# A change to a kernel

A Trainium2 kernel in Tile. Each change is traced through the code before it is run; then its result is given, and at the end why.

## The inputs

From the reference program:

~~~python
D_MODEL = 2048
BATCH = 1
SEQ = 256
DEPTH = 1
MLA_HEADS = 8
MLA_NOPE = 128
MLA_ROPE = 64
MLA_QK = MLA_NOPE + MLA_ROPE
MLA_V = 128
Q_LORA = 512
KV_LORA = 256
ROPE_THETA = 10000.0
Q_BLOCK = 128
ML_HEADS = 8
ML_DQK = 128
ML_DV = 128
ML_CONV = 4
ML_CHUNK = 64
F_BIAS_LO = 3.0
F_BIAS_HI = 6.0
MLA_W = MLA_HEADS * MLA_V
ML_W = ML_HEADS * ML_DV
N_GROUPS = 4
EXP_PER_GROUP = 8
N_EXPERTS = N_GROUPS * EXP_PER_GROUP
TOP_K = 2
D_FF_EXPERT = 512
EPS = 1e-6
IN_SIZES = (Q_LORA, KV_LORA, MLA_ROPE, 2 * ML_HEADS * ML_DQK, ML_HEADS * ML_DV, ML_W, ML_HEADS, ML_HEADS, D_MODEL, D_MODEL)
IN_COLS = Q_LORA + KV_LORA + MLA_ROPE + 2 * ML_HEADS * ML_DQK + ML_HEADS * ML_DV + ML_W + 2 * ML_HEADS + 2 * D_MODEL
kernel_name = "hybrid_mla_mlstm_hmoe_adaln"
~~~

The reference program's inputs, by name, type and shape:

~~~text
x: float32 [1, 256, 2048]
c: float32 [1, 2048]
positions: int32 [1, 256]
w_ada: float32 [1, 2048, 12288]
b_ada: float32 [1, 12288]
norm_mix_g: float32 [1, 2048]
w_in: float32 [1, 2048, 9040]
q_a_norm_g: float32 [1, 512]
w_uq: float32 [1, 512, 1536]
kv_a_norm_g: float32 [1, 256]
w_ukv: float32 [1, 256, 2048]
q_norm_g: float32 [1, 192]
k_norm_g: float32 [1, 192]
conv_w: float32 [1, 4, 2048]
conv_b: float32 [1, 2048]
b_mlstm_gates: float32 [1, 2, 8]
mlstm_norm_g: float32 [1, 1024]
w_proj_a: float32 [1, 1024, 2048]
w_proj_b: float32 [1, 1024, 2048]
w_out: float32 [1, 2048, 2048]
norm_ffn_g: float32 [1, 2048]
w_group: float32 [1, 2048, 4]
b_group: float32 [1, 4]
w_router: float32 [1, 2048, 32]
b_router: float32 [1, 32]
w_gate_e: float32 [1, 32, 2048, 512]
w_up_e: float32 [1, 32, 2048, 512]
w_down_e: float32 [1, 32, 512, 2048]
~~~

## The kernel

This version passes the check below. Parts that the changes do not touch are left out, as marked.

~~~python
from contextlib import ExitStack
import numpy as np
import concourse.bass as bass
import concourse.tile as tile
from concourse import mybir
from concourse._compat import with_exitstack
F32 = mybir.dt.float32
F32R = mybir.dt.float32r
I32 = mybir.dt.int32
U32 = mybir.dt.uint32
AF = mybir.ActivationFunctionType
ALU = mybir.AluOpType
AX = mybir.AxisListType
PSUM = bass.MemoryType.PSUM
P = 128
T = 256
D = 2048
KT = D // P
H = 8
EPS = 1e-6
# ... lines 21 to 41 stand in the diff
ADA_SKIP = 12
HEAD_N = 7 + HEAD_QK
WHOLE = 8
def _slots(*spec):
    out, n = {}, 0
    for name, w in spec:
        out[name] = slice(n, n + w)
        n += w
    return out, n
COLS, NCOLS = _slots(("b_ada", 96), ("mix_g", 16), ("qa_g", 4), ("kva_g", 2), ("qn_g", 1), ("qr_g", 1), ("kn_g", 1),
                     ("kr_g", 1), ("conv_w", 64), ("conv_b", 16), ("ml_g", 8), ("ffn_g", 16), ("gate_b", 16),
                     ("route_b", 36), ("inv", 1), ("cond", 16))
CONST, NCONST = _slots(("ident", 128), ("ustrict", 128), ("iota1", 128), ("giota", 32), ("eiota", 32),
                       ("ltmask", 32), ("static", 32), ("ecol", 1), ("scol", 1))
MASKS, NMASKS = _slots(("causal", 128), ("mask_st", 384), ("upper", 256), ("rot", 128), ("dup", 128), ("sel8", 64), ("sel2", 8))
DENSE = 0
HEAVY = [("dense", 0)]
LIGHT = [("stack", r, 4) for r in (3, 7, 11)] + [("stack", 1, 2)] + [("stack", r, 4) for r in (15, 19, 23)]
LAST = ("stack", 27, 4)
@with_exitstack
# ... lines 62 to 68 stand in the diff
    big = ctx.enter_context(tc.tile_pool(name="big", bufs=9))
    w4 = ctx.enter_context(tc.tile_pool(name="w4", bufs=W4))
    gx = ctx.enter_context(tc.tile_pool(name="gx", bufs=8))
    def bank(name):
# ... lines 73 to 78 stand in the diff
        return x.rearrange("p a t -> p (a t)")
    def by2(x):
        return x.rearrange("p (a t) -> p a t", t=T)
    xs = keep.tile([P, KT, T], F32, name="xs")
    cols = keep.tile([P, NCOLS], F32, name="cols")
    const = keep.tile([P, NCONST], F32, name="const")
    mod = keep.tile([P, 96], F32, name="mod")
    gs = keep.tile([P, 2, KT], F32, name="gs")
# ... lines 87 to 96 left out
    def con(name, a=0, b=None, p1=P):
        s = CONST[name]
        return const[:p1, s.start + a:(s.stop if b is None else s.start + b)]
    ident = con("ident")
    crow = u8("crow")
    nc.sync.dma_start(crow[0:1], c)
    for i in range(2):
        nc.sync.dma_start(xs[:, 8 * i:8 * i + 8], xT[:, 8 * i:8 * i + 8])
# ... lines 105 to 107 left out
    cond = u8("cond")
    for i in range(4):
        s = slice(i * 512, (i + 1) * 512)
        b = bank("cb")
        pe.matmul(b, ones[0:1], crow[0:1, s], start=True, stop=True)
        act.activation(cond[:, s], b, AF.Silu)
    pool.memset(lg, NEG)
    vec.tensor_scalar(bada1, col("b_ada", 0, 96), 1.0, None, op0=ALU.add)
    def ada(i):
        raw = u8("raw")
        nc.sync.dma_start(raw, w_ada[i])
        vec.scalar_tensor_tensor(raw, raw, 1.0, cond, op0=ALU.mult, op1=ALU.mult, accum_out=mod[:, i:i + 1])
    def ada_bias(a, b):
        vec.tensor_tensor(mod[:, a:b], mod[:, a:b], col("b_ada", a, b - a), op=ALU.add)
    def ada_gain(which, k0, k1, base, g):
        s = slice(base + k0, base + k1)
        if k1 - k0 == 1:
            vec.tensor_scalar(gs[:, which, k0:k1], mod[:, s], bada1[:, s], col(g, k0), op0=ALU.add, op1=ALU.mult)
        else:
            vec.tensor_tensor(gs[:, which, k0:k1], mod[:, s], bada1[:, s], op=ALU.add)
            vec.tensor_tensor(gs[:, which, k0:k1], gs[:, which, k0:k1], col(g, k0, k1 - k0), op=ALU.mult)
# ... lines 129 to 134 stand in the diff
    masks = a1.tile([P, NMASKS], F32, name="masks")
    def msk(name, a=0, b=None, p1=P):
        s = MASKS[name]
        return masks[:p1, s.start + a:(s.stop if b is None else s.start + b)]
# ... lines 139 to 145 stand in the diff
        return by2(t2(name, dt))
    def split(raw):
        n = raw.shape[-1]
        both = w8("whl", F32R)
        hi, lo = both[:, :n], both[:, 1024:1024 + n]
        keep = tc.keep_in_program_order if pinned else lambda x: x
        keep(act.activation(hi, raw, AF.Copy))
        keep(vec.tensor_tensor(lo, raw, hi.bitcast(F32), op=ALU.subtract))
        return hi, lo
    pinned = []
    def split_act(src, name, make=None):
        hi, lo = [make(name + x, "tx" + x, F32R) if make else pair(name + x, F32R) for x in "hl"]
        act.activation(hi, src, AF.Copy)
        vec.tensor_tensor(lo, src, hi.bitcast(F32), op=ALU.subtract)
        return hi, lo
    def mm3(out, wh, wl, xh, xl, first, last):
        pe.matmul(out, wh, xh, start=first, stop=False)
        pe.matmul(out, wh, xl, start=False, stop=False)
        pe.matmul(out, wl, xh, start=False, stop=last)
    ssum = bank("ssum")
    for i in range(8):
        sq = pair("sq")
        act.activation(sq, xs[:, 2 * i:2 * i + 2], AF.Square)
        for j in range(2):
            pe.matmul(ssum[:, :T], ones, sq[:, j], start=i + j == 0, stop=i + j == 8)
    rstd = t2("rstd")
    rsqrt(rstd[:, :T], ssum[:, :T], D)
    hh = [u8("hh", F32R).rearrange("p (k t) -> p k t", t=T) for _ in range(2)]
    hl = [u8("hl", F32R).rearrange("p (k t) -> p k t", t=T) for _ in range(2)]
# ... lines 175 to 179 left out
    ada_done = {47: lambda: ada_bias(32, 48), 79: lambda: ada_gain(1, 0, KT, 64, "ffn_g"),
                63: lambda: ada_bias(48, 64), 95: lambda: ada_bias(80, 96)}
    side, pend = [], []
    ticks, headless = [0], [False, 0]
    def step():
        while side:
            try:
                next(side[0])
                return
            except StopIteration:
                side.pop(0)
    def tick():
# ... lines 192 to 195 left out
        if headless[1] > ADA_SKIP and rest_ada and (ticks[0] * ADA_NUM) // ADA_DEN > ((ticks[0] - 1) * ADA_NUM) // ADA_DEN:
            i = rest_ada.pop(0)
            ada(i)
            ada_done.get(i, lambda: None)()
    def emit():
        w, fn, after = pend.pop(0)
# ... lines 202 to 205 left out
    def push(raw, fn, after=None):
        pend.append((split(raw), fn, after))
        if len(pend) > 1:
            emit()
    def flush():
        while pend:
            emit()
    def load(src):
        raw = u8("raw")
        nc.sync.dma_start(raw, src)
        return raw
    def push_block(raw, out, kt, xh, xl, after=None):
        for h in range(kt // 8):
            def fn(wh, wl, h=h):
                for k in range(8):
                    n = h * 8 + k
                    s = slice(k * P, (k + 1) * P)
                    mm3(out, wh[:, s], wl[:, s], xh(n), xl(n), n == 0, n == kt - 1)
            push(raw[:, h * 1024:(h + 1) * 1024], fn, after if h == kt // 8 - 1 else None)
    def evac(src, name, gain=None):
        t = t2(name)
        if gain:
            act.activation(t, src, AF.Identity, scale=col(gain))
        else:
            act.activation(t, src, AF.Copy)
        return by2(t)
    def square(src):
        t = t2("sq")
        act.activation(t, src, AF.Square)
        return by2(t)
    hb = [bank("hb") for _ in range((HEAD_N + 1) // 2)]
    hblk = [hb[i // 2][:, (i % 2) * T:(i % 2 + 1) * T] for i in range(HEAD_N)]
    part = {}
    def half_pair(src, half, after):
        raw = load(src[half])
        b = bank("hp")
        for i in range(2):
            push_block(raw[:, i * 1024:(i + 1) * 1024], b[:, i * T:(i + 1) * T], 8, lambda k: hhk(k + 8 * half),
                       lambda k: hlk(k + 8 * half), (lambda: after(b)) if i else None)
    def v_half(nh, half, after):
        vb = [bank("vb") for _ in range(2)]
        for g in range(2):
            raw = load(w_mlv[nh, 2 * half + g])
            for q in range(2):
                def fn(wh, wl, n0=g * 4 + q * 2):
                    for j in range(2):
                        n = n0 + j
                        k = n + 8 * half
                        ns = slice(j * 512, j * 512 + 512)
                        for tt in range(2):
                            ts = slice(tt * P, (tt + 1) * P)
                            pe.matmul(vb[tt], hhk(k)[:, ts], wh[:, ns], start=n == 0, stop=False)
                            pe.matmul(vb[tt], hlk(k)[:, ts], wh[:, ns], start=False, stop=False)
                            pe.matmul(vb[tt], hhk(k)[:, ts], wl[:, ns], start=False, stop=n == 7)
                push(raw[:, q * 1024:(q + 1) * 1024], fn, (lambda: after(vb)) if g == 1 and q == 1 else None)
            yield
    def keep_part(*keys):
        def after(bs):
            for key, b in zip(keys, bs if isinstance(bs, list) else [bs]):
                part[key] = t2("part") if key[0] == "qk" else tx("part", "txl")[:, :512]
                act.activation(part[key], b, AF.Copy)
        return after
    def add_part(*keys, then=None):
        def after(bs):
            for key, b in zip(keys, bs if isinstance(bs, list) else [bs]):
                vec.tensor_tensor(part[key], b, part[key], op=ALU.add)
            if then:
                then()
        return after
    def first_halves():
        for i in range(6):
            half_pair(w_half[i], 0, keep_part(("qk", i)))
            yield
        for nh in range(2):
            yield from v_half(nh, 0, keep_part(("v", nh, 0), ("v", nh, 1)))
# ... lines 281 to 283 left out
    trig = t2("trig")
    cs, sn = trig[:, :T], trig[:, T:]
    def rope_tables():
        pi = a2.tile([P, T], I32, name="pi", tag="t2")
        nc.sync.dma_start(pi, pos.to_broadcast([P, T]))
        pf = t2("pf")
# ... lines 290 to 292 left out
        kq, uq = t2("kq"), t2("uq")
# ... lines 294 to 302 left out
    cq, sqc, ckv, nar, qk = [], [], [], [], [None] * 8
    def conv(i, src):
        if qk[i // 2] is None:
            qk[i // 2] = pairx("qk", "txh")
        t = qk[i // 2]
        y = t[:, i % 2]
        act.activation(y, src, AF.Identity, bias=col("conv_b", i), scale=col("conv_w", 48 + i))
        for s in (1, 2, 3):
            vec.scalar_tensor_tensor(y[:, s:], src[:, :T - s], col("conv_w", 16 * (3 - s) + i), y[:, s:],
# ... lines 312 to 314 left out
    def head_out():
        cq.extend(evac(hb[i], "cq") for i in range(2))
        ckv.append(evac(hb[2], "ckv"))
        nar.append(t2("nar"))
        act.activation(nar[0][:, :T], hblk[6], AF.Copy)
        sqc.extend(square(hb[i]) for i in range(3))
        yield
        tc.keep_in_program_order(act.activation(trig, trig, AF.Sin))
# ... lines 323 to 345 left out
        for i, (src, g, rr) in enumerate(((cq[0], "qa_g", r[:, :T]), (cq[1], "qa_g", r[:, :T]), (ckv[0], "kva_g", r[:, T:]))):
# ... lines 347 to 352 left out
    vv, kro = [], []
# ... lines 354 to 381 left out
        if which not in stat:
# ... lines 383 to 396 left out
    def q_gemm():
        for ch in (2, 0, 1):
            raw = load(w_uq[ch])
            for half in range(2):
                b = bank("qb")
                def fn(wh, wl, b=b):
                    for j in range(2):
                        for k in range(4):
                            s = slice(j * 512 + k * P, j * 512 + (k + 1) * P)
                            xh, xl = cn[k // 2]
# ... lines 407 to 417 left out
    def k_rope():
# ... lines 419 to 423 left out
        kro.append(None)
        kro.append(kd[:, T:])
# ... lines 426 to 429 left out
    def qk_scale():
        rqf = rq.rearrange("p a h -> p (a h)")
        act.activation(rqf, stat["q"][:, 0:16], AF.Sqrt, bias=epsc, scale=1.0 / 192)
        row = a2.tile([8, T], F32, name="rrow", tag="t2")
        act.activation(row, stat["k"][:8, :T], AF.Sqrt, bias=epsc[:8], scale=1.0 / 192)
        vec.reciprocal(rqf, rqf)
        vec.tensor_scalar(rqf, rqf, SC, None, op0=ALU.mult)
        vec.reciprocal(row, row)
        yield
        act.activation(sel2, msk("sel2", p1=40), AF.Copy)
# ... lines 440 to 452 left out
    def kv_gemm():
        xh, xl = cn[2]
        raw = load(w_ukv[0])
        for half in range(2):
            bs = [bank("kb") for _ in range(2)]
            def fn(wh, wl, bs=bs):
                for i in range(4):
                    for k in range(2):
                        s = slice(i * 256 + k * P, i * 256 + (k + 1) * P)
                        mm3(bs[i // 2][:, (i % 2) * T:(i % 2 + 1) * T], wh[:, s], wl[:, s], xh[:, k], xl[:, k], k == 0, k == 1)
            def after(bs=bs, half=half):
                for i in range(2):
                    s = square(bs[i])
                    kn[2 * half + i] = evac(bs[i], "kn", "kn_g")
                    side.append(head_stat("k", 2 * half + i, s, kro[1]))
            push(raw[:, half * 1024:(half + 1) * 1024], fn, after)
        raw = load(w_ukv[1])
        for nh in range(2):
            vb = [bank("vb") for _ in range(2)]
            def fn(wh, wl, vb=vb):
                for k in range(2):
                    ns = slice(k * 512, k * 512 + 512)
                    for tt in range(2):
                        ts = slice(tt * P, (tt + 1) * P)
                        pe.matmul(vb[tt], xh[:, k, ts], wh[:, ns], start=k == 0, stop=False)
                        pe.matmul(vb[tt], xl[:, k, ts], wh[:, ns], start=False, stop=False)
                        pe.matmul(vb[tt], xh[:, k, ts], wl[:, ns], start=False, stop=k == 1)
# ... lines 480 to 486 stand in the diff
            push(raw[:, nh * 1024:(nh + 1) * 1024], fn, after)
    def vslice(v, st, h):
        return v[h // 4][st][:, (h % 4) * P:(h % 4 + 1) * P]
    oT = [None] * 4
    def score(out, h, ts, ns):
        pr = h // 2
        pe.matmul(out, qn[pr][:, h % 2, ts], kn[pr][:, h % 2, ns], start=True, stop=False)
        pe.matmul(out, qr[pr // 2][:, pr % 2, ts], kr[pr][:, h % 2, ns], start=False, stop=True)
    def softmax(s, h0, nh, w, tt):
        sv = s.rearrange("p (h w) -> p h w", w=w)
        mx = a1.tile([P, 8], F32, name="mx", bufs=4)
        vec.tensor_reduce(mx[:, :nh], sv, axis=AX.X, op=ALU.max)
        vec.scalar_tensor_tensor(mx[:, :nh], mx[:, :nh], -1.0, rq[:, tt, h0:h0 + nh], op0=ALU.mult, op1=ALU.mult)
        for h in range(nh):
            act.activation(sv[:, h], sv[:, h], AF.Exp, bias=mx[:, h:h + 1], scale=rq[:, tt, h0 + h:h0 + h + 1],
                           accum_out=mx[:, 4 + h:5 + h])
        vec.reciprocal(mx[:, 4:4 + nh], mx[:, 4:4 + nh])
        vec.tensor_tensor(sv, sv, mx[:, 4:4 + nh, None].to_broadcast([P, nh, w]), op=ALU.mult)
        return sv
    def attend():
        for quad in range(2):
            sb = bank("sb")
            for i in range(4):
                score(sb[:, i * P:(i + 1) * P], quad * 4 + i, slice(0, P), slice(0, P))
            s = t2("sm")
            vec.tensor_tensor(s.rearrange("p (h w) -> p h w", w=P), sb.rearrange("p (h w) -> p h w", w=P),
                              msk("causal")[:, None, :].to_broadcast([P, 4, P]), op=ALU.add)
# ... lines 514 to 516 left out
            for pr in range(2):
                hp = quad * 2 + pr
                sb = bank("sb")
                for i in range(2):
                    score(sb[:, i * T:(i + 1) * T], hp * 2 + i, slice(P, T), slice(0, T))
                s = t2("sm")
                sv, bv = by2(s), by2(sb)
                act.activation(sv[:, :, 0:P], bv[:, :, 0:P], AF.Copy)
                vec.tensor_tensor(sv[:, :, P:T], bv[:, :, P:T], msk("causal")[:, None, :].to_broadcast([P, 2, P]), op=ALU.add)
                p1.append(softmax(s, hp * 2, 2, T, 1))
                yield
            yield
            for pr in range(2):
                hp = quad * 2 + pr
                pts = []
                for i in range(2):
# ... lines 533 to 536 left out
                    pt = t2("pt")
                    act.activation(pt[:, :384], pb[:, :384], AF.Copy)
                    pts.append(pt)
# ... lines 540 to 550 left out
        for nh in range(2):
# ... lines 552 to 556 left out
    def ml_gates():
        li = a1.tile([P, 2, 8], F32, name="li")
        lf = a1.tile([P, 6, 16], F32, name="lf")
        gb = bank("gb")
# ... lines 561 to 563 left out
        gv = gb.rearrange("p (a c) -> p a c", c=P)
# ... lines 565 to 572 left out
        vec.tensor_scalar(u, e, 1.0, None, op0=ALU.add)
# ... lines 574 to 576 left out
        vec.tensor_tensor(d, d, u, op=ALU.mult)
        vec.tensor_tensor(l, l, d, op=ALU.subtract)
        vec.tensor_scalar(f, f, 0.0, None, op0=ALU.min)
        vec.tensor_tensor(nlf, l, f, op=ALU.subtract)
# ... lines 581 to 598 left out
        sc = [a2.tile([8, 384], F32, name=f"sc{i}", tag="t2") for i in range(2)]
# ... lines 600 to 619 left out
    def ml_heads():
        acol, m = ml["acol"], ml["m"]
        db = bank("db")
        for h in range(H):
# ... lines 624 to 630 left out
            dd = t2("dd")
# ... lines 632 to 647 left out
        dn = a2.tile([8, T], F32, name="dn", tag="t2")
# ... lines 649 to 651 left out
        dn = split_rows(dn)
# ... lines 653 to 677 left out
    def wide_gemm(srcs, name, xh, xl, after):
        bs = [bank(name) for _ in range(2)]
        last = 4 * len(srcs) - 1
        for g, src in enumerate(srcs):
            raw = load(src)
            for q in range(2):
# ... lines 684 to 691 left out
                push(raw[:, q * 1024:(q + 1) * 1024], fn, (lambda: after(bs)) if 4 * g + 2 * q + 1 == last else None)
    firsts, n_first = first_halves(), 0
    for k in range(KT):
        ada(16 + k)
        ada(k)
        raw = u8("raw")[:, :HEAD_N * P]
        nc.sync.dma_start(raw, w_head[k])
# ... lines 699 to 702 left out
        if k == KT - 1:
# ... lines 704 to 706 left out
        hp = t2("hp")
        vec.scalar_tensor_tensor(hp[:, :T], xs[:, k], gs[:, 0, k:k + 1], rstd[:, :T], op0=ALU.mult, op1=ALU.mult)
        if k < WHOLE:
            h = hp[:, T:]
            act.activation(h, hp[:, :T], AF.Identity, bias=mod[:, k:k + 1])
            for j in range(HEAD_N):
                pe.matmul(hblk[j], raw[:, j * P:(j + 1) * P], h, start=k == 0 and j % 2 == 0, stop=False)
            act.activation(hhk(k), h, AF.Copy)
            vec.tensor_tensor(hlk(k), h, hhk(k).bitcast(F32), op=ALU.subtract)
# ... lines 716 to 718 left out
        act.activation(hhk(k), hp[:, :T], AF.Identity, bias=mod[:, k:k + 1])
        vec.scalar_tensor_tensor(hlk(k), hp[:, :T], mod[:, k:k + 1], hhk(k).bitcast(F32), op0=ALU.add, op1=ALU.subtract)
        for j0, j1 in ((0, 6), (6, HEAD_N)):
            def fn(wh, wl, j0=j0, j1=j1, k=k):
                for j in range(j0, j1):
                    s = slice((j - j0) * P, (j - j0 + 1) * P)
                    mm3(hblk[j], wh[:, s], wl[:, s], hhk(k), hlk(k), k == 0 and j % 2 == 0,
                        k == KT - 1 and (j % 2 == 1 or j == HEAD_N - 1))
            push(raw[:, j0 * P:j1 * P], fn, after_head if k == KT - 1 and j1 == HEAD_N else None)
        while n_first < 14 * (k - 7) // 8:
            next(firsts)
            n_first += 1
    for _ in firsts:
        pass
    for i in range(6):
        half_pair(w_half[i], 1, add_part(("qk", i), then=lambda i=i: side.append(conv_pair(i))))
# ... lines 735 to 738 left out
    side += [qk_scale(), ml_gates(), attend()]
    def gate_out(pr):
        def then():
            so[pr] = part["o", pr]
            act.activation(so[pr], so[pr], AF.Sigmoid)
        return add_part(("o", pr), then=then)
    for pr in range(4):
        half_pair(w_half[6 + pr], 1, gate_out(pr))
    flush()
    side.append(ml_heads())
    mixed, gated, mxs = [None] * 4, [None] * 4, [None] * 8
# ... lines 750 to 756 stand in the diff
    def turn_over(nh):
        for j in range(2):
            b = bank("mt")
            for i in range(2):
                for tt in range(2):
                    o = i * T + tt * P
                    pe.transpose(b[:, o:o + P], gated[nh][tt][:, (2 * j + i) * P:(2 * j + i + 1) * P], ident)
            mxs[2 * nh + j] = split_act(by2(b), "mx")
    def proj(i):
        nh = i % 4
        src, w = (oT, w_pa) if i < 4 else (hm, w_pb)
        def after(bs):
            store = mixed if i < 4 else gated
            for tt in range(2):
                t = store[nh][tt]
                vec.tensor_tensor(t, bs[tt], t, op=ALU.mult)
                if i >= 4:
                    vec.tensor_tensor(t, t, mixed[nh][tt], op=ALU.add)
            if i >= 4:
                turn_over(nh)
        if nh == 0:
            while src[3] is None:
                step()
        wide_gemm([w[nh, g] for g in range(2)], "pjb", pick(src, 0), pick(src, 1), after)
    for i in range(8 + GATE_AHEAD):
        if i < 8:
            gate(i)
        if i >= GATE_AHEAD:
            proj(i - GATE_AHEAD)
    def slab(e, w, ch):
        return w[bass.ds(e, 1), ch].rearrange("a p k -> p (a k)")
    def expert_slab(r, w, ch):
# ... lines 789 to 820 stand in the diff
            else:
                cw = bank("cw")
                pe.matmul(cw[:, :T], sel_w(), weights(), start=True, stop=True)
                wt = s2("wt")
                act.activation(wt[:, :T], cw[:, :T], AF.Copy)
            for f in range(4):
                g, dst = gb[f][:, :T], at[f // 2][:, (f % 2) * T:(f % 2 + 1) * T]
                bc = bias[:, 4 * u + f:4 * u + f + 1]
                y = wt[:, T:] if u else dst
                act.activation(bc, gb[f][:, T:T + 1], AF.Copy)
                vec.tensor_tensor(y, g, rstd2, op=ALU.mult)
                if u == 0:
                    act.activation(dst, y, AF.Silu, bias=bc)
# ... lines 834 to 866 stand in the diff
    nc.scalar.dma_start(wr, w_rt)
    accs = t2("accs")
# ... lines 869 to 887 stand in the diff
    for n in range(KT):
        b = bank("wo")
        def after(b=b, n=n):
            vec.scalar_tensor_tensor(xs[:, n], b[:, :T], mod[:, 32 + n:33 + n], xs[:, n], op0=ALU.mult, op1=ALU.add)
            sq = t2("sq") if n else accs
# ... lines 893 to 917 stand in the diff
    rsqrt(rstd2, sb2[:, :T], D)
# ... lines 919 to 925 stand in the diff
    vec.tensor_scalar(lsb, lsb, lcol, None, op0=ALU.add)
    tb = bank("tb")
    for tt in range(2):
        for i, x in ((0, lsb), (2, rstd2[:36])):
# ... lines 930 to 966 stand in the diff
            for tt in range(2):
                for i in range(4):
                    pe.transpose(rb[tt][:, i * P:(i + 1) * P], xs[:, 4 * q + i, tt * P:(tt + 1) * P], ident)
            s = slice(q * 512, (q + 1) * 512)
            keep = tc.keep_in_program_order if pinned else lambda x: x
            keep(act.activation(xr[0][:, s], rb[0], AF.Copy))
            keep(vec.tensor_copy(xr[1][:, s], rb[1]))
            yield
    R = {}
    def router():
        tv = tb[:, 0:T].rearrange("p (a c) -> p a c", c=P)
        rb = col("route_b", 0, 36)
        vec.tensor_tensor(lg[:, :, 0:4], tv[:, :, 0:4], rb[:, None, 0:4].to_broadcast([P, 2, 4]), op=ALU.add)
        vec.tensor_tensor(lg[:, :, 8:40], tv[:, :, 4:36], rb[:, None, 4:36].to_broadcast([P, 2, 32]), op=ALU.add)
        rcol = small("rcol", [P, 2])
        act.activation(rcol, tb[:, T:].rearrange("p (a c) -> p a c", c=P)[:, :, 0], AF.Copy)
        R["rcol"] = rcol
        work = s2("work")
        parts, n = [], 0
        for shape in ((2, 2, 32), (2, 32), (2, 32), (2, 32), (2, 2, 8), (2, 2, 8), (2, 8), (2, 8)):
            w = int(np.prod(shape))
            pat = "p (a b c) -> p a b c" if len(shape) == 3 else "p (a b) -> p a b"
            parts.append(work[:, n:n + w].rearrange(pat, **dict(zip("abc", shape))))
# ... lines 990 to 1015 left out
        rank = small("rank", [32, 1])
        perm = small("perm", [32, 32])
# ... lines 1018 to 1020 left out
        vec.scalar_tensor_tensor(rk[:, 32:64], cnt[:, 0:32], cnt[:, 32:33], rk[:, 0:32], op0=ALU.is_gt, op1=ALU.add,
                                 accum_out=rank)
        vec.tensor_scalar(perm, con("eiota", p1=32), rank, None, op0=ALU.is_equal)
# ... lines 1024 to 1055 left out
        qT = small("qT", [32, 2, T])
# ... lines 1057 to 1069 left out
        R.update(qs=qs, qT=qT, perm=perm)
# ... lines 1071 to 1074 left out
        vec.tensor_scalar(cap, rank, 3.0, 32.0, op0=ALU.is_lt, op1=ALU.mult)
# ... lines 1076 to 1089 left out
        R.update(spill=spill, permo=permo)
        yield
    reg = {}
    def expert(r):
        if r not in reg:
            reg[r] = nc.sync.value_load(R["order"][0:1, r:r + 1], min_val=0, max_val=NE - 1)
        return reg[r]
    routed = {}
    def used(r):
        if r not in routed:
            routed[r] = nc.sync.value_load(R["order"][0:1, 32 + r:33 + r], min_val=0, max_val=2 * T) != 0
        return routed[r]
    def store(i):
        nc.sync.dma_start(outT[:, 4 * i:4 * i + 4], xs[:, 4 * i:4 * i + 4])
    def accumulate(d, src):
        vec.scalar_tensor_tensor(xs[:, d], src, mod[:, 80 + d:81 + d], xs[:, d], op0=ALU.mult, op1=ALU.add)
    def prep(r0, E):
        C = P // E
        qs = R["qs"]
        G = s2("G")
        gt = [G[:, tt * P:(tt + 1) * P] for tt in range(2)]
        gw = [G[:, T + tt * P:T + (tt + 1) * P] for tt in range(2)]
        for tt in range(2):
            g3 = gt[tt].rearrange("p (e s) -> p e s", e=E)
            vec.tensor_tensor(g3, qs[:, 0, tt, r0:r0 + E, None].to_broadcast([P, E, C]),
                              con("iota1", 0, C)[:, None, :].to_broadcast([P, E, C]), op=ALU.is_equal)
            vec.tensor_tensor(gw[tt].rearrange("p (e s) -> p e s", e=E), g3,
                              qs[:, 1, tt, r0:r0 + E, None].to_broadcast([P, E, C]), op=ALU.mult)
            vec.tensor_scalar(gt[tt], gt[tt], R["rcol"][:, tt:tt + 1], None, op0=ALU.mult)
        cb = bank("cb")
        for tt in range(2):
            pe.transpose(cb[:, tt * P:(tt + 1) * P], gw[tt], ident)
        gT = s2("gT", F32R)
        wc = mo.tile([P, 1], F32, name="wc", bufs=3)
        vec.tensor_reduce(wc, cb[:, :T], axis=AX.X, op=ALU.add)
        vec.tensor_scalar(gT[:, :T], cb[:, :T], 0.0, None, op0=ALU.is_gt)
        xg = u8("xg")
        for q in range(4):
            b = bank("xb")
            for i in range(4):
                k = 4 * q + i
                for tt in range(2):
                    pe.matmul(b[:, i * P:(i + 1) * P], xr[tt][:, k * P:(k + 1) * P], gt[tt], start=tt == 0, stop=tt == 1)
            dst = xg[:, q * 512:(q + 1) * 512]
            for i in range(4):
                k, ks = 4 * q + i, slice(i * P, (i + 1) * P)
                if i % 2:
                    vec.tensor_scalar(dst[:, ks], b[:, ks], gs[:, 1, k:k + 1], mod[:, 48 + k:49 + k], op0=ALU.mult, op1=ALU.add)
                else:
                    act.activation(dst[:, ks], b[:, ks], AF.Identity, bias=mod[:, 48 + k:49 + k], scale=gs[:, 1, k:k + 1])
        return xg, gT, wc
    pre = {}
    def together(calls):
        head = calls[-1]()
        with tc.issue_after(head.ins):
            for call in calls[:-1]:
                call()
    def stack(r0, E, last):
        C = P // E
        xg, gT, wc = pre[r0]
        ranks = range(r0, r0 + E)
        gu = [bank("gu") for _ in range(2)]
        def packed(out, x, k, ws, cut, first, stop):
            def one(j):
                return lambda: pe.matmul(out[j * C:(j + 1) * C, :], x[:, k * P + j * C:k * P + (j + 1) * C], ws[j][:, cut],
                                         start=first, stop=stop)
            return [one(j) for j in range(E)]
        for m in range(8):
            ch = 4 * (m % 2) + m // 2
            u, k0 = ch // 4, 4 * (ch % 4)
            ws = [fetch_used(expert_slab(n, w_gu, ch), n) for n in ranks]
            calls = []
            for i in range(4):
                k = k0 + i
                calls.append(packed(gu[u], xg, k, ws, slice(i * 512, (i + 1) * 512), k == 0, k == KT - 1))
# ... lines 1165 to 1169 left out
        s = s2("s")
        act.activation(s, gu[0], AF.Silu)
        vec.scalar_tensor_tensor(s, gu[1], wc, s, op0=ALU.mult, op1=ALU.mult)
# ... lines 1173 to 1176 left out
        aT = s2("aT")
        act.activation(aT, ab, AF.Copy)
        def finish(ch, yb, parts=1):
            yh, yl = s2("yh", F32R), s2("yl", F32R)
            for i in range(parts):
                s = slice(i * 512 // parts, (i + 1) * 512 // parts)
                act.activation(yh[:, s], yb[:, s], AF.Copy)
                vec.tensor_tensor(yl[:, s], yb[:, s], yh[:, s].bitcast(F32), op=ALU.subtract)
            return ch, yh, yl
        def combine(ch, yh, yl):
            for pr in range(2):
                ob = bank("ob")
                for i in range(2):
                    ds_ = slice((2 * pr + i) * P, (2 * pr + i + 1) * P)
                    o = ob[:, i * T:(i + 1) * T]
                    pe.matmul(o, yh[:, ds_], gT[:, :T], start=True, stop=False)
                    pe.matmul(o, yl[:, ds_], gT[:, :T], start=False, stop=True)
                for i in range(2):
                    accumulate(4 * ch + 2 * pr + i, ob[:, i * T:(i + 1) * T])
# ... lines 1196 to 1202 stand in the diff
            together(calls[0])
            for group in calls[1:3]:
                for call in group:
                    call()
            if final:
                for n, slot in zip(ranks, ws):
                    nc.sync.dma_start(slot[:, 3 * 512:], expert_slab(n, w_dn, ch)[:, 3 * 512:], cond=used(n))
                combine(*done)
                done = None
# ... lines 1212 to 1215 left out
            if done:
                combine(*done)
            done = finish(ch, yb, 2 if final else 1)
            if final:
                assert streams[0] is None
                for i in range(3):
                    store(i)
            yield E
        combine(*done)
        if last:
            store(3)
    route, tiles = router(), x1_rows()
    for what in FIRST:
# ... lines 1229 to 1235 stand in the diff
        pass
    pinned.clear()
# ... lines 1238 to 1244 stand in the diff
        for i in range(-1 if gen else 0, len(units)):
            if i >= 0:
                if not ready(units[i]):
                    pre[units[i][1]] = prep(*units[i][1:])
                gen = unit(units[i])
            for what in gen:
                if what != "act":
                    yield what
                else:
                    if i + 1 < len(units) and not ready(units[i + 1]):
                        pre[units[i + 1][1]] = prep(*units[i + 1][1:])
                    yield "act"
# ... lines 1257 to 1264 stand in the diff
            i = 1 - i
        got = next(streams[i], None)
        if got == "act":
# ... lines 1268 to 1279 stand in the diff
            for _ in stream([LAST]):
                pass
            for k in range(4):
                store(k)
        n_spill = nc.values_load(R["spill"][0:1, 32:33], min_val=0, max_val=NE - 1)
        with tc.For_i(0, n_spill, 1) as i:
# ... lines 1286 to 1299 stand in the diff
_TWO_PI = 2.0 * np.pi
C1 = 6.28125
C2 = float(np.float32(np.floor((_TWO_PI - C1) * 2.0 ** 21) / 2.0 ** 21))
C3 = float(np.float32(_TWO_PI - C1 - C2))
def _constants():
    k = np.zeros((P, NCONST), np.float32)
    m = np.zeros((P, NMASKS), np.float32)
# ... lines 1307 to 1332 left out
    st = np.where(e == DENSE, -1.0e6, 0.0)
# ... lines 1334 to 1337 left out
def _layout(v):
# ... lines 1339 to 1347 left out
    part = [w_in[:, o[i]:o[i + 1]] for i in range(10)]
    cq, ckv, kpe, mqk, mlv, mlo, mi, mf, ga, gb = part
    gap = np.zeros((D, 24), w_in.dtype)
    head = np.concatenate([cq, ckv, kpe, mi, gap, mf, gap, mqk[:, :P * HEAD_QK]], 1).reshape(KT, P, HEAD_N * P)
# ... lines 1352 to 1365 left out
    gu = np.concatenate([f("w_gate_e")[0], f("w_up_e")[0]], 2)
    gu = gu.reshape(NE, 4, 4, P, 2, 512).transpose(0, 4, 1, 3, 2, 5).reshape(NE, 8, P, 2048)
    dn = f("w_down_e")[0].reshape(NE, 4, P, 4, 512).transpose(0, 3, 2, 1, 4).reshape(NE, 4, P, 2048)
# ... lines 1369 to 1409 left out
def kernel(**inputs):
# ... lines 1411 to 1413 left out
    arrays, args = {}, []
    for name, a in _layout(inputs).items():
        a = np.ascontiguousarray(a)
        arrays[f"in_{name}_dram"] = a
        args.append(nc.dram_tensor(f"in_{name}_dram", a.shape, mybir.dt.from_np(a.dtype), kind="ExternalInput").ap())
    args.append(nc.dram_tensor("out_0_dram", (P, KT, T), F32, kind="ExternalOutput").ap())
# ... lines 1420 to 1424 left out
~~~

## The check

Each version is built for the chip and then run in the instruction-level simulator with its race detector on. The run must end, and the outputs must be finite and agree with the reference within bounds. A version can fail by a data race, a semaphore race, a deadlock, NaN or inf, wrong values, a read of memory that it has not written, or a refusal by the build. The simulator fills memory that was never written with NaN and refuses most reads of bytes that still belong to an earlier tile. Tile gives a tile its slot at its first write; tiles of one tag take their slots in the order in which the code first writes them, while other ready work may be reordered; a deadlock over slots is found when the kernel is built. The race detector takes semaphore waits and drains, with what follows from them, as order. Queue order serves between TensorE's matmuls and transposes, except in the row-tile case below; on another engine it does not order a compute instruction's write after an earlier compute instruction's read, whatever the distance. It also counts as data races, when nothing orders them, two engines on one PSUM bank and 32-partition quadrant, reads included; two matmuls from different row tiles of one tiling mode into one bank and quadrant; and two Pool instructions in which different Q7 cores both read or both write the same 16 partitions, the cores being counted from each operand's start partition. A wait on an engine's compute instruction covers its earlier compute instructions. Most reads of SBUF or PSUM bytes last written under another tensor's name are refused, padding included.

## Change 1, to the kernel above

~~~diff
--- before.py
+++ after.py
@@ -21,21 +21,16 @@
 NE = 32
 NEG = -1.0e30
 HEAD_QK = 4
-A2_BUFS = 25
+A2_BUFS = 21
 B2 = 10
-SKIP = [0, 1]
-BIG2 = 4
-FIRST_RING = 6
+SKIP = [1, 2]
+BIG2 = 3
+FOR_XG = (0, 7)
 EARLY = (1, 1)
-AHEAD2 = 6
-AHEAD_B = 2
-TURN0 = 0
+BEFORE = 6
 FIRST = "prrrtrtrtrtr"
-HTURN = [1, 1]
 HEAVY_SHARE = 0.2
 W4 = 3
-AHEAD = 6
-AH0 = 0
 ADA_NUM = 2.9
 ADA_DEN = 7
 GATE_AHEAD = 4
@@ -62,7 +57,17 @@
 def decoder_layer_kernel(ctx, tc, xT, c, pos, cols_d, const_d, mask_d, w_ada, w_head, w_half, w_blk, w_mlv, w_pa, w_pb, w_out,
                          w_uq, w_ukv, w_rt, w_gu, w_dn, outT):
     nc = tc.nc
-    act, vec, pe, pool = nc.scalar, nc.vector, nc.tensor, nc.gpsimd
+    act, vec, pool = nc.scalar, nc.vector, nc.gpsimd
+    in_order = []
+    class pe:
+        @staticmethod
+        def matmul(*args, **kw):
+            ins = nc.tensor.matmul(*args, **kw)
+            return tc.keep_in_program_order(ins) if in_order else ins
+        @staticmethod
+        def transpose(*args, **kw):
+            ins = nc.tensor.transpose(*args, **kw)
+            return tc.keep_in_program_order(ins) if in_order else ins
     ctx.enter_context(tc.manual_schedule(engines={mybir.EngineType.SP}))
     keep = ctx.enter_context(tc.tile_pool(name="keep", bufs=1))
     psum = ctx.enter_context(tc.tile_pool(name="psum", bufs=8, space=PSUM))
@@ -73,6 +78,9 @@
         return psum.tile([P, 512], F32, name=name, tag="bank")
     def u8(name, dt=F32):
         return big.tile([P, 2048], dt, name=name, tag="u8")
+    def v8(name, dt=F32):
+        return late[0].tile([P, 2048], dt, name=name, tag="u8b")
+    late = []
     def w8(name, dt=F32):
         return w4.tile([P, 2048], dt, name=name, tag="w8")
     def flat(x):
@@ -129,6 +137,9 @@
     def rsqrt(out, ssum, n):
         act.activation(out, ssum, AF.Ln, bias=epsc, scale=1.0 / n)
         act.activation(out, out, AF.Exp, scale=-0.5)
+    heads = ExitStack()
+    gl = heads.enter_context(tc.tile_pool(name="gl", bufs=8, side="right"))
+    gv = heads.enter_context(tc.tile_pool(name="gv", bufs=4, side="right"))
     phase_a = ExitStack()
     a1 = phase_a.enter_context(tc.tile_pool(name="a1", bufs=1))
     a2 = phase_a.enter_context(tc.tile_pool(name="a2", bufs=A2_BUFS))
@@ -139,7 +150,7 @@
     def t2(name, dt=F32):
         return a2.tile([P, 512], dt, name=name, tag="t2")
     def tx(name, which, dt=F32):
-        return gx.tile([P, 516], dt, name=name, tag=which)
+        return (gl if which == "txl" else gx).tile([P, 516], dt, name=name, tag=which)
     def pairx(name, which, dt=F32):
         return by2(tx(name, which, dt)[:, :512])
     def pair(name, dt=F32):
@@ -480,7 +491,7 @@
             def after(vb=vb):
                 row = []
                 for tt in range(2):
-                    v = t2("vv")
+                    v = gv.tile([P, 512], F32, name="vv", tag="vv")
                     act.activation(v, vb[tt], AF.Copy)
                     row.append(v)
                 vv.append(row)
@@ -750,7 +761,7 @@
     def gate(i):
         store, nh = (mixed, i) if i < 4 else (gated, i - 4)
         def after(bs):
-            store[nh] = [t2("mx") for _ in range(2)]
+            store[nh] = [t2("mx") if i < 4 else gv.tile([P, 512], F32, name="gx", tag="vv") for _ in range(2)]
             for s, b in zip(store[nh], bs):
                 act.activation(s, b, AF.Sigmoid)
         wide_gemm([w_blk[i, g] for g in range(4)], "ga", hhk, hlk, after)
@@ -789,32 +800,22 @@
         return slab(expert(r), w, ch)
     def load_expert(e, w, ch):
         if isinstance(e, int):
-            n = ch + (0 if w is w_gu else 8)
-            return ahead[n] if n < len(ahead) else fetch(w[e, ch])
+            return ahead[ch + (0 if w is w_gu else 8)]
         return fetch(slab(e, w, ch))
-    def ahead1(gen):
-        prev = None
-        for item in gen:
-            if prev is not None:
-                yield prev
-            prev = item
-        yield prev
-    def dense(e, sel_w, weights, xh, xl):
-        W = T + 2
-        def gu(u):
+    def dense(e, sel_w, weights, xg, freed=lambda: None):
+        W = T + 1
+        for u in range(2):
+            gb = [bank("gu") for _ in range(4)]
             for ch in range(4):
                 raw = load_expert(e(), w_gu, 4 * u + ch)
-                for a in range(2):
-                    yield 4 * ch + 2 * a, split(raw[:, a * 1024:(a + 1) * 1024])
-        for u in range(2):
-            gb = [bank("gu") for _ in range(4)]
-            for k0, (wh, wl) in ahead1(gu(u)):
-                for k in (k0, k0 + 1):
+                for i in range(4):
+                    k = 4 * ch + i
                     for f in range(4):
-                        s = slice((k - k0) * 512 + f * P, (k - k0) * 512 + (f + 1) * P)
-                        mm3(gb[f][:, :W], wh[:, s], wl[:, s], xh[k // 2][:, k % 2, :W], xl[k // 2][:, k % 2, :W],
-                            k == 0, k == KT - 1)
-                yield 0.5
+                        pe.matmul(gb[f][:, :W], raw[:, i * 512 + f * P:i * 512 + (f + 1) * P], xg[k // 2][:, k % 2, :W],
+                                  start=k == 0, stop=k == KT - 1)
+                    if i == 3:
+                        freed()
+                    yield 0.25
             if u == 0:
                 at = [s2("at") for _ in range(2)]
                 bias = mo.tile([P, 8], F32, name="bias", bufs=2)
@@ -834,33 +835,24 @@
                 else:
                     vec.scalar_tensor_tensor(dst, y, bc, dst, op0=ALU.add, op1=ALU.mult)
                     vec.tensor_tensor(dst, dst, wt[:, :T], op=ALU.mult)
-        for f2 in range(2):
-            t = at[f2]
-            th, tl = s2("ath", F32R), s2("atl", F32R)
-            act.activation(th, t, AF.Copy)
-            vec.tensor_tensor(tl, t, th.bitcast(F32), op=ALU.subtract)
-            at[f2] = (th, tl)
         yield "act"
-        def dn():
-            for ch in range(4):
-                raw = load_expert(e(), w_dn, ch)
-                for a in range(2):
-                    yield 2 * ch + a, split(raw[:, a * 1024:(a + 1) * 1024])
-        for n, (wh, wl) in ahead1(dn()):
-            if n % 2 == 0:
-                bs = [bank("dd") for _ in range(2)]
-            for d in range(4):
-                o = bs[d // 2][:, (d % 2) * T:(d % 2 + 1) * T]
-                for j in range(2):
-                    f = (n % 2) * 2 + j
-                    s = slice(j * 512 + d * P, j * 512 + (d + 1) * P)
-                    fs = slice(j * T, (j + 1) * T)
-                    mm3(o, wh[:, s], wl[:, s], at[n % 2][0][:, fs], at[n % 2][1][:, fs], f == 0 and d % 2 == 0,
-                        f == 3 and d % 2 == 1)
-            if n % 2:
+        for ch in range(4):
+            raw = load_expert(e(), w_dn, ch)
+            bs = [bank("dd") for _ in range(2)]
+            for f in range(4):
                 for d in range(4):
-                    accumulate(2 * (n - 1) + d, bs[d // 2][:, (d % 2) * T:(d % 2 + 1) * T])
-            yield 0.5
+                    pe.matmul(bs[d // 2][:, (d % 2) * T:(d % 2 + 1) * T], raw[:, f * 512 + d * P:f * 512 + (d + 1) * P],
+                              at[f // 2][:, (f % 2) * T:(f % 2 + 1) * T], start=f == 0 and d % 2 == 0,
+                              stop=f == 3 and d % 2 == 1)
+                if f == 3:
+                    freed()
+                    for d in range(4):
+                        accumulate(4 * ch + d, bs[d // 2][:, (d % 2) * T:(d % 2 + 1) * T])
+                yield 0.25
+    heads.close()
+    right = ctx.enter_context(tc.tile_pool(name="right", bufs=3, side="right", reuse_waits="tile"))
+    def x8(name, dt=F32):
+        return right.tile([P, 2048], dt, name=name, tag="x8")
     while len(rest_ada) > 16:
         tick()
     wr = a1.tile([P, KT * 36], F32, name="wr")
@@ -869,19 +861,19 @@
     lb = bank("lb")
     last = {}
     ahead = []
-    def prefetch(how=load):
+    KINDS = [u8] * 3 + [x8] * 3 + [u8] * 6
+    def prefetch(make=u8):
         n = len(ahead)
-        ahead.append(how(w_gu[DENSE, n] if n < 8 else w_dn[DENSE, n - 8]))
-    xgh, xgl = [], []
-    def split_ffn(n, x, xg):
+        ahead.append(make("raw"))
+        nc.sync.dma_start(ahead[n], w_gu[DENSE, n] if n < 8 else w_dn[DENSE, n - 8])
+    xgs = []
+    def scaled(n, x):
+        if n % 2 == 0:
+            xgs.append(tx("xg", "txh").rearrange("p (k t) -> p k t", t=T + 2))
+        xg = xgs[-1][:, n % 2]
         vec.tensor_scalar(xg[:, :T], x[:, :T], gs[:, 1, n:n + 1], None, op0=ALU.mult)
-        pool.tensor_copy(xg[:, T:T + 2], mod[:, 48 + n:49 + n].to_broadcast([P, 2]))
-        if n % 2 == 0:
-            xgh.append(tx("xgh", "txh", F32R).rearrange("p (k t) -> p k t", t=T + 2))
-            xgl.append(tx("xgl", "txl", F32R).rearrange("p (k t) -> p k t", t=T + 2))
-        hi, lo = [x[-1][:, n % 2, :T + 2] for x in (xgh, xgl)]
-        act.activation(hi, xg[:, :T + 2], AF.Copy)
-        vec.tensor_tensor(lo, xg[:, :T + 2], hi.bitcast(F32), op=ALU.subtract)
+        pool.tensor_copy(xg[:, T:T + 1], mod[:, 48 + n:49 + n])
+        return xg
     def logit(n, xg):
         yield
         pe.matmul(lb[:36, :T + 1], wr[:, n * 36:(n + 1) * 36], xg[:, :T + 1], start=n == 0, stop=n == KT - 1)
@@ -893,25 +885,29 @@
             act.activation(sq[:, :T], xs[:, n], AF.Square)
             if 0 < n < KT - 1:
                 pool.tensor_tensor(accs[:, :T], accs[:, :T], sq[:, :T], op=ALU.add)
-            xg = t2("xg")
-            split_ffn(n, xs[:, n], xg)
             last[0] = sq
-            side.append(logit(n, xg))
+            side.append(logit(n, scaled(n, xs[:, n])))
             if n == KT - 4:
                 tc.keep_in_program_order(act.activation(warm, epsc, AF.Ln))
         push_block(load(w_out[n]), b[:, :T], KT, pick(mxs, 0), pick(mxs, 1), after)
-        if n >= KT - AHEAD + AH0:
-            prefetch()
+        if n >= KT - 9:
+            prefetch(KINDS[n - KT + 9])
     flush()
     first = dense(lambda: DENSE, lambda: con("ident", DENSE, DENSE + 1, p1=32).to_broadcast([32, P]),
-                  lambda: R["qT"][:, 1], xgh, xgl)
+                  lambda: R["qT"][:, 1], xgs, lambda: freed())
     while rest_ada:
         tick()
-    while len(ahead) < AHEAD2:
-        prefetch()
-    started = 0.0
+    while len(ahead) < 12:
+        prefetch(KINDS[len(ahead)])
+    through = [0]
+    ring = [w8] * W4 + [v8] * (BIG2 - 2)
+    def freed():
+        i = through[0]
+        through[0] += 1
+        if i not in FOR_XG:
+            ring.append(KINDS[i])
     for _ in range(EARLY[0]):
-        started += next(first)
+        next(first)
     sb2 = bank("ss2")
     pe.matmul(sb2[:, :T], ones, accs[:, :T], start=True, stop=False)
     pe.matmul(sb2[:, :T], ones, last[0][:, :T], start=False, stop=True)
@@ -919,7 +915,7 @@
     while side:
         step()
     for _ in range(EARLY[1]):
-        started += next(first)
+        next(first)
     act.activation(lcol, lb[:36, T:T + 1], AF.Copy)
     lsb = t2("lsb")[:36, :T]
     vec.tensor_tensor(lsb, lb[:36, :T], rstd2[:36], op=ALU.mult)
@@ -930,37 +926,33 @@
             pe.transpose(tb[:, (i + tt) * P:(i + tt) * P + 36], x[:, tt * P:(tt + 1) * P], con("ident", 0, 36, p1=36))
     phase_a.close()
     mo = ctx.enter_context(tc.tile_pool(name="mo", bufs=1, reuse_waits="tile"))
-    big2 = ctx.enter_context(tc.tile_pool(name="big2", bufs=BIG2, reuse_waits="tile"))
+    late.append(ctx.enter_context(tc.tile_pool(name="big2", bufs=BIG2, reuse_waits="tile")))
     b2 = ctx.enter_context(tc.tile_pool(name="b2", bufs=B2, reuse_waits="tile"))
     def s2(name, dt=F32):
         return b2.tile([P, 512], dt, name=name, tag="t2b")
-    def v8(name, dt=F32):
-        return big2.tile([P, 2048], dt, name=name, tag="u8b")
-    turn = [TURN0] + HTURN
     def fetch(src):
-        turn[0] += 1
-        raw = v8("rawb") if (turn[0] * turn[1]) // turn[2] > ((turn[0] - 1) * turn[1]) // turn[2] else u8("raw")
+        raw = v8("rawb")
         nc.sync.dma_start(raw, src)
         return raw
-    ring = []
-    room, borrowed = [u8] * FIRST_RING, []
+    borrowed = []
     def fetch_used(src, rank, cut=None):
-        if room:
-            make = room.pop(0)
-            ring.append(make("ring"))
+        slot = ring.pop(0)
+        new = slot in (u8, v8, w8, x8)
+        if new:
+            make, slot = slot, slot("ring")
             if make is not u8:
-                borrowed.append(ring[-1])
-            nc.sync.dma_start(ring[-1], src)
-            return ring[-1]
-        ring.append(ring.pop(0))
-        s = slice(0, cut)
-        nc.sync.dma_start(ring[-1][:, s], src[:, s], cond=used(rank))
-        return ring[-1]
+                borrowed.append(slot)
+        ring.append(slot)
+        if new:
+            assert cut is None
+            nc.sync.dma_start(slot, src)
+        else:
+            s = slice(0, cut)
+            nc.sync.dma_start(slot[:, s], src[:, s], cond=used(rank))
+        return slot
     def small(name, shape, dt=F32):
         return mo.tile(shape, dt, name=name)
     xr = [v8("xr") for _ in range(2)]
-    for _ in range(AHEAD_B):
-        prefetch(fetch)
     def x1_rows():
         for q in range(4):
             rb = [bank("rb") for _ in range(2)]
@@ -1196,7 +1188,6 @@
         done = None
         for ch in range(4):
             final = last and ch == 3
-            assert not (final and room)
             ws = [fetch_used(expert_slab(n, w_dn, ch), n, 3 * 512 if final else None) for n in ranks]
             yb = bank("yb")
             calls = [packed(yb, aT, f, ws, slice(f * 512, (f + 1) * 512), f == 0, f == 3) for f in range(4)]
@@ -1229,7 +1220,7 @@
         if what == "p":
             pinned.append(1)
         elif what == "f":
-            started += next(first)
+            next(first)
         else:
             next(route if what == "r" else tiles, None)
     for _ in (*route, *tiles):
@@ -1238,7 +1229,7 @@
     def unit(u):
         if u[0] == "dense":
             r = u[1]
-            return dense(lambda: expert(r), lambda: R["perm"][:, r:r + 1].to_broadcast([32, P]), lambda: R["qT"][:, 1], xgh, xgl)
+            return dense(lambda: expert(r), lambda: R["perm"][:, r:r + 1].to_broadcast([32, P]), lambda: R["qT"][:, 1], xgs)
         return stack(u[1], u[2], u is LIGHT[-1])
     def stream(units, gen=None):
         ready = lambda u: u[0] == "dense" or u[1] in pre
@@ -1257,8 +1248,12 @@
     heavy, light = stream(HEAVY, first), stream(LIGHT)
     n_light = 12.0 * sum(u[2] for u in LIGHT)
     n_heavy = HEAVY_SHARE * n_light
-    streams, total, done = [heavy, light], (n_heavy, n_light), [started, 0.0]
-    forced, later = [], [v8] * 2 + [w8] * W4
+    for _ in range(BEFORE):
+        next(first)
+    pre[LIGHT[0][1]] = prep(*LIGHT[0][1:])
+    in_order.append(1)
+    streams, total, done = [heavy, light], (n_heavy, n_light), [0.0, 0.0]
+    forced = []
     while any(streams):
         i = forced.pop(0) if forced else int(done[0] / total[0] > done[1] / total[1])
         if not streams[i]:
@@ -1268,12 +1263,10 @@
             forced = [1 - i] * SKIP[i]
         elif got:
             done[i] += got
-            if i == 1 and done[1] == 4 * FIRST_RING / 2:
-                room.append(u8)
-            if not streams[0] and later:
-                room.append(later.pop(0))
         else:
             streams[i] = None
+        if not streams[0]:
+            in_order.clear()
     ring[:] = [slot for slot in ring if not any(slot is b for b in borrowed)]
     with tc.If(nc.values_load(R["spill"][0:1, 33:34], min_val=0, max_val=2 * T + NE) != 0):
         with tc.If(nc.values_load(R["order"][0:1, 32 + LAST[1]:33 + LAST[1]], min_val=0, max_val=2 * T) != 0):
@@ -1286,14 +1279,13 @@
             e = nc.sync.value_load(R["spill"][0:1, bass.ds(i, 1)], min_val=0, max_val=NE - 1)
             which = s2("which")[:32, :P]
             vec.tensor_copy(which, R["permo"][:, bass.ds(i, 1)].to_broadcast([32, P]))
-            del xgh[:], xgl[:]
+            del xgs[:]
             for k in range(KT):
                 tb = bank("tb")
                 for tt in range(2):
                     pe.transpose(tb[:, tt * P:(tt + 1) * P], xr[tt][:, k * P:(k + 1) * P], ident)
-                xg = s2("xg")
-                split_ffn(k, tb, xg)
-            for _ in dense(lambda: e, lambda: which, lambda: R["qT"][:, 0], xgh, xgl):
+                scaled(k, tb)
+            for _ in dense(lambda: e, lambda: which, lambda: R["qT"][:, 0], xgs):
                 pass
             for k in range(4):
                 store(k)
~~~

### Trace

1. Hunks in order.
 - Constants: `A2_BUFS` 25→21, `BIG2` 4→3, `SKIP`, `FOR_XG`, `BEFORE`; the AHEAD and TURN names go.
 - `pe` becomes a wrapper that pins order while `in_order` is non-empty.
 - `v8` now goes through `late`. Right-side pools are added: `gl` (8 × 516 fp32) and `gv` (4 × 512 fp32).
 - `txl` goes to `gl`; `vv` and the gated tiles go to `gv`, tag `vv`.
 - `dense` loses its splits and uses plain fp32 with W = 257. `heads.close()` follows it, then pool `right` (3 × 2048).
 - `prefetch` fills 12 tiles by `KINDS`; `scaled` replaces `split_ffn`; `freed` is new.
 - `fetch` always uses `v8`; `fetch_used` makes ring tiles. The main loop runs six early steps, an early `prep`, and then pins PE.

2. Space. Phase A: a2 loses 4 × 2048 = 8192 bytes and `gv` gains 8192; `txl` only moves. Phase B: gx loses 8 × 2080 = 16640 (2064 bytes padded to a multiple of 32), big2 loses 8192, `right` adds 24576, so the net is −256. The space freed by heads is 16640 + 8192 = 24832 ≥ 24576. No growth.

3. xg bytes. `tx("xg", "txh")` is viewed as 2 × 258. `scaled` writes columns 0..255 and column 256; `logit` reads `:T + 1`, and `dense` reads `:W` = 257. Column 257 is unread. The 16 calls make 8 tiles in 8 slots. Pool copies SBUF to SBUF in the main path, and in the spill path VectorE, not Pool, reads the PSUM `tb`. This closes.

4. Gated tiles: 8 in 4 slots. `gate(4)` and `gate(5)` take all four once `vv` is done; `proj(0)` steps until `oT[3]` exists before it emits `gate(4)`'s tail. `gate(6)`'s Sigmoid then needs `gated[0]` released, which happens in `proj(4)`, later in the code. Is that a cycle? `gate(6)` and `gate(7)` hold 4 of 8 banks, while the projections rotate 2. ScalarE is not manually scheduled (`engines={mybir.EngineType.SP}`) and `in_order` is still empty, so later ready splits and matmuls may overtake. `proj(4)` needs two banks plus `mt`, within four. How many banks `ml_heads` needs is in left-out lines. No cycle is visible in the printed lines.

5. `heads.close()`. `push` leaves one entry in `pend`, so the last part of `proj(7)` (which reads `gated[3]`) is emitted inside the `w_out` loop, after the close. Its reads still precede, in code, the first `x8` write: prefetch index 3 falls at n = 10 while that entry is emitted at n = 0. A release depends on all accessors, so this is sound if accesses after the close are counted. Whether the builder refuses them is not shown; this remains an open risk.

6. u8 count. Prefetches at n = 7..15 take indices 0..8, of which six are `u8`. With `cond` that is seven of nine, leaving two for `w_out` and ada loads. After `rest_ada` is empty `cond` is free, and indices 9..11 bring the total to nine. `EARLY` gives 2 yields and `BEFORE` gives 6, eight in all: chunks 0 and 1 are freed. Index 0 is in `FOR_XG`, so its slot serves `xg` in `prep`; index 1 appends `u8` to the ring. The ring then has 3 `w8`, 1 `v8` and 1 `u8`. No overdraft here.

7. v8 count. `big2` has `BIG2` = 3 slots of tag `u8b`. `xr = [v8("xr") for _ in range(2)]` takes two, and they stay live because every `prep` reads `xr`. `[v8] * (BIG2 - 2)` is one entry, made into a tile by the fourth `fetch_used` of the first light group (m = 0 fetches four: w8, w8, w8, v8). All three slots are now held. Does anything else ask for the tag?

8. `fetch` does: `raw = v8("rawb")`. `load_expert` calls it whenever `e` is not an int. Is that reached while the ring lives? `heavy = stream(HEAVY, first)` with `HEAVY = [("dense", 0)]`. In `stream`, `range(-1 if gen else 0, len(units))` gives i = −1 (the generator `first`, the int `DENSE`, served by `ahead`) and then i = 0. At i = 0, `gen = unit(units[i])` builds `dense(lambda: expert(r), ...)` with r = 0. `expert(0)` is a loaded register, so its first `load_expert` takes `fetch`, and hence a fourth `u8b` tile.

9. When does that happen? A dense run yields 0.25 for each of 32 + 16 steps, 12 in all; `first` has 10 left after its eight early steps. Light yields 12 × (6 × 4 + 2) = 312, and `n_heavy` = 62.4. Heavy reaches 10 when light is near 10 / 62.4 × 312 = 50, about one stack into seven. So in code the `rawb` DMA comes with some 260 light fetches still ahead, and the first light group has already created the ring's v8 tile.

10. Who can free a slot? The ring tile is appended back by `ring.append(slot)` and popped again as the ring rotates (at most 14 entries), with `nc.sync.dma_start(slot[:, s], ..., cond=used(rank))` and matmuls. Its last access is therefore far later than the `rawb` DMA. `borrowed` only drops it after the loop. `xr` is read by later `prep` calls and by the spill path.

11. Can later work overtake? SP is under `manual_schedule`, so its DMAs stay in written order; the blocked `rawb` load stands before the ring's later loads on the same queue. PE is pinned too: `in_order.append(1)` ran before the loop and is cleared only when `streams[0]` ends, which is after the blocked dense run. The rawb load waits for the ring tile's release, and that release waits for accesses behind the load.

12. Was there room earlier? The old code had `BIG2 = 4`, giving two slots beside `xr`, and ring `v8` entries came from `later`, added only once `streams[0]` was finished. The change removes both that delay and the slot.

13. Weighing: step 7 to 11 gives a circular wait over tag `u8b`, independent of data and schedule. The access after close in step 5 is only a possible refusal. The build is expected to stop on a slot deadlock.

Verdict before the run: it deadlocks (chance of passing: 6 in 100).

### Result

The version deadlocked.

~~~text
DeadlockException: Deadlock detected!
Tile rawb_7317 (needed by I-7318, InstDMACopy from kernel.py::935) is waiting for a slot of tag 'u8b' of pool 'big2' (bufs=3); all of that tag's slots are held by ring_6565, xr_6279, xr_6280.
If the tiles on a line above must be live at the same time, raise bufs= for their tag or give some of them another tag.
  line 1412, in kernel: with tile.TileContext(nc) as tc:
~~~

## Trying a fix

Steps 7 to 11 found it: `rawb_7317` is rank 0's first load in `fetch`, `ring_6565` the ring's `v8` tile, `xr_6279` and `xr_6280` the rows, filling `bufs=3`. The entry `[v8] * (BIG2 - 2)` set it off; the ring must leave `fetch` one slot.

~~~diff
--- before.py
+++ after.py
@@ -901,5 +901,5 @@
         prefetch(KINDS[len(ahead)])
     through = [0]
-    ring = [w8] * W4 + [v8] * (BIG2 - 2)
+    ring = [w8] * W4
     def freed():
         i = through[0]
~~~

Each `rawb` then follows the previous one's matmuls in code, so one slot suffices without a cycle. The first light group still finds four distinct entries: three `w8` and the `u8` that the eighth early step appends. The full ring has 13 tiles, and no pool grows. Remaining risks are the accesses after `heads.close()`, the bank order with PE pinned, and faults hidden behind this deadlock; the printed counts favour a pass. Chance of passing: 82 in 100.

The patched version passed the check.

The pass confirms that tag `u8b` now has room for rank 0's loads, and that the early close and the bank order got through the check; the patched version was not run on a chip. The patch cures the fault. It gives up the ring's `v8` tile, and with one slot each `rawb` load waits for the matmuls on the one before. Another place is `load_expert`, which could take rank 0's slabs from the ring.

## Why change 1 failed

A tag's slot is reused only after its holder's last access, and the build stops when all of the tag's slots are held and every holder's last access is ordered behind the tile that wants a slot. The rule comes from Tile's slot allocation. The earlier kernel had `BIG2 = 4` and added the ring's `v8` entries only once `streams[0]` was finished, so rank 0's loads never competed with them.

On a chip. The build stops while the instructions are being ordered, so no program exists and nothing reaches a chip.

The trace in hindsight. Steps 7 to 11 decided the case, and they hold. The recounts agree: 12 per dense run, 10 left after eight early steps, 12 × 26 = 312, 62.4, about 50 light units, some 262 light fetches still ahead, and 3 + 1 + 10 = 14 ring entries, of which the patched version keeps 13.

Step 4 rested partly on left-out lines, and step 5 on what the builder does with an access after `heads.close()`. The patched version keeps the `gated` tiles in `gv` and the early close, so neither stopped its build or its run.

To carry over. When a change keeps a tile of a small pool in a long-lived rotating ring, list every other caller that makes a tile of that tag while the ring lives. Compare the simultaneous holders with `bufs`, and check whether any order, by pinned issue or by dependences, puts the holder's later accesses behind the new tile's first write.
